# A change to a kernel

A Trainium2 kernel in raw Bass. Each change is traced through the code before it is run; then its result is given, and at the end why.

## The inputs

From the reference program:

~~~python
D_MODEL = 2048
BATCH = 1
SEQ = 256
DEPTH = 2
HEAD_DIM = 128
DN_HEADS = 6
DN_CONV = 4
DN_CHUNK = 64
POOL_WINDOWS = (2, 4, 8, 16)
POOL_GROUPS = 4
POOL_GROUP_DIM = 128
SWA_HEADS = 6
SWA_KV_HEADS = 2
SWA_WINDOW = 128
SWA_BLOCK = 128
ROPE_THETA = 10000.0
D_FF = 5632
FFN_CONV = 3
NORM_EPS = 1e-6
DN_W = DN_HEADS * HEAD_DIM
POOL_W = POOL_GROUPS * POOL_GROUP_DIM
SWA_W = SWA_HEADS * HEAD_DIM
SWA_KV_W = SWA_KV_HEADS * HEAD_DIM
MIX_W = DN_W + POOL_W + SWA_W
IN_SIZES = (3 * DN_W, DN_W, DN_HEADS, DN_HEADS, POOL_W, SWA_W, SWA_KV_W, SWA_KV_W)
IN_W = int(sum(IN_SIZES))
IN_OFFSETS = tuple(int(v) for v in np.cumsum(IN_SIZES)[:-1])
kernel_name = "hybrid_parallel_heads_deltanet_pool_swa"
_drawn_inputs = setup_inputs
def setup_inputs(seed: int = 0) -> dict:
    key = jax.random.key(seed)
    ks = jax.random.split(key, 24)
    f32 = jnp.float32
    def nrm(k, shape, scale):
        return jax.random.normal(k, shape, f32) * scale
    def gain(k, shape):
        return 1.0 + 0.02 * jax.random.normal(k, shape, f32)
    x = jax.random.normal(ks[0], (BATCH, SEQ, D_MODEL), f32)
    offs = jax.random.randint(ks[1], (BATCH, 1), 0, 1024)
    positions = (offs + jnp.arange(SEQ)[None, :]).astype(jnp.int32)
    dt = jnp.exp(jax.random.uniform(ks[2], (DEPTH, DN_HEADS), f32, math.log(1e-3), math.log(1e-1)))
    return {
        "x": x,
        "positions": positions,
        "norm_mix_pre": gain(ks[3], (DEPTH, D_MODEL)),
        "w_in": nrm(ks[4], (DEPTH, D_MODEL, IN_W), D_MODEL ** -0.5),
        "dn_conv_w": nrm(ks[5], (DEPTH, DN_CONV, 3 * DN_W), DN_CONV ** -0.5),
        "dn_a_log": jnp.log(jax.random.uniform(ks[6], (DEPTH, DN_HEADS), f32, 1.0, 16.0)),
        "dn_dt_bias": dt + jnp.log(-jnp.expm1(-dt)),
        "dn_norm_w": gain(ks[7], (DEPTH, HEAD_DIM)),
        "pool_w": nrm(ks[8], (DEPTH, POOL_GROUPS, POOL_GROUP_DIM, POOL_GROUP_DIM), POOL_GROUP_DIM ** -0.5),
        "pool_scale": gain(ks[9], (DEPTH, POOL_W)),
        "swa_sinks": nrm(ks[10], (DEPTH, SWA_HEADS), 1.0),
        "w_out": nrm(ks[11], (DEPTH, MIX_W, D_MODEL), MIX_W ** -0.5),
        "norm_mix_post": gain(ks[12], (DEPTH, D_MODEL)),
        "norm_ffn_pre": gain(ks[13], (DEPTH, D_MODEL)),
        "ffn_w_up": nrm(ks[14], (DEPTH, D_MODEL, 2 * D_FF), D_MODEL ** -0.5),
        "ffn_conv_w": nrm(ks[15], (DEPTH, FFN_CONV, 2 * D_FF), FFN_CONV ** -0.5),
        "ffn_conv_b": nrm(ks[16], (DEPTH, 2 * D_FF), 0.01),
        "ffn_w_down": nrm(ks[17], (DEPTH, D_FF, D_MODEL), D_FF ** -0.5),
        "norm_ffn_post": gain(ks[18], (DEPTH, D_MODEL)),
    }
def setup_inputs(seed=0):
    import zlib
    import numpy as np
    out = dict(_drawn_inputs(seed))
    spreads = {}
    factors = {'dn_norm_w': 3.948, 'pool_scale': 3.342, 'ffn_conv_b': 4.825, 'norm_ffn_post': 3.385}
    for name, (base, spread) in spreads.items():
        noise = np.random.default_rng([zlib.crc32(name.encode()), seed]).standard_normal(out[name].shape)
        drawn = base * np.exp(spread * noise) if base else spread * noise
        out[name] = jnp.asarray(drawn.astype(out[name].dtype))
    for name, factor in factors.items():
        out[name] = (out[name] * factor).astype(out[name].dtype)
    return out
~~~

## The kernel

This version passes the check below. Parts that the changes do not touch are left out, as marked.

~~~python
from contextlib import ExitStack
import concourse.bass as bass
import itertools
import numpy as np
from concourse import mybir
F32 = mybir.dt.float32
F32R = mybir.dt.float32r
I32 = mybir.dt.int32
ALU = mybir.AluOpType
ACT = mybir.ActivationFunctionType
AX = mybir.AxisListType
P = 128
D = 2048
T = 256
TT = T // P
KT = D // P
DEPTH = 2
HD = 128
DN_H = 6
DN_TILES = 3 * DN_H
DN_TAPS = 4
CH = 64
# ... lines 23 to 39 left out
NBA = 2 * DN_H
GW_ALL = KT * NBA + P - NBA
N_IN, N_OUT, N_UP, N_DOWN = 20, KT // 2, 2 * FT // 2, FT // 2
# ... lines 43 to 62 left out
TURNED = tuple([(a, 0), (b, 0)] + [(bank, n) for bank in rest for n in range(2)]
# ... lines 64 to 72 left out
R_PRE, R_FFN, R_DNC, R_PS = 0, KT, 2 * KT, 2 * KT + DN_TAPS * DN_TILES
# ... lines 74 to 85 left out
def constants():
    c = np.zeros((P, C_ALL), np.float32)
    i, j = np.arange(P)[:, None], np.arange(P)[None, :]
    same = (i // CH) == (j // CH)
# ... lines 90 to 103 left out
def trunk(nc, a, out):
    with ExitStack() as ctx:
        def sb(name, shape, dt=F32):
            return ctx.enter_context(nc.sbuf_tensor(name, shape, dt))
        used = {}
        def sem(name):
            if name not in used:
                used[name] = ctx.enter_context(nc.semaphore(name))
            return used[name]
        x = sb("x", [P, TT, D])
        h_both = sb("h_both", [P, KT, 2, T], F32R)
        h_hi, h_lo = h_both[:, :, 0, :], h_both[:, :, 1, :]
        raw = sb("raw", [P, 2, 4096])
        w_hi = sb("w_hi", [P, 5, 1024], F32R)
        w_lo = sb("w_lo", [P, 5, 1024], F32R)
        gw = sb("gw", [P, GW_ALL])
        gw_hi = sb("gw_hi", [P, GW_ALL], F32R)
        gw_lo = sb("gw_lo", [P, GW_ALL], F32R)
        gate_rows = sb("gate_rows", [P, T])
        act_t = sb("act_t", [P, FT, T])
        scr = sb("scratch", [P, 18, 512])
        const = sb("const", [P, C_ALL])
        cos_t = sb("cos_t", [P, T])
        sin_t = sb("sin_t", [P, T])
        par_all = sb("par", [P, DEPTH, R_ALL])
        pool_w = sb("pool_w", [P, NPOOL, P])
        heads_all = sb("heads", [P, DEPTH, 3, DN_H])
        small = sb("small", [P, 64])
        gate = sb("gate", [P, 7, DN_H, TT])
        gate_g = sb("gate_g", [P, 7, 4])
        gtmp = sb("gtmp", [P, 4, DN_H, TT])
        ba = sb("ba", [P, TT, NBA])
        vec = sb("vec", [P, 11, 4])
        soft = sb("soft", [P, 4, REP, 2])
        mhalf = sb("mhalf", [P, 16])
        inv_rms = sb("inv_rms", [P, T])
        scaled = sb("scaled", [P, 2, 2, T])
        gate_half = scaled[:, 0, 0, :]
        ps = ctx.enter_context(nc.psum_tensor("ps", [P, 8, 512], F32))
        ident = const[:, C_ID:C_ID + P]
        upper = const[:, C_U:C_U + P]
        lower = const[:, C_LS:C_LS + P]
        block = const[:, C_BD:C_BD + P]
        inv_pair = inv_rms[:].unsqueeze(1).broadcast_to([P, 2, T])
        h_tok = scr[:, 0:8, :].rearrange("p a (b n) -> p (a b n)", b=1).rearrange("p (t d) -> p t d", t=TT)
# ... lines 149 to 151 left out
        half = scr[:, 0:2, :].rearrange("p a (b n) -> p a b n", b=2)
        summed = scr[:, 2:4, :].rearrange("p a (b n) -> p a b n", b=2)
        (q_s, k_s, v_s, z_s, attn, _, _, kbeg, kdec, vb, pw, resid, u_m, e1, e2, vs, gb, eg_row) = (
            scr[:, i, :] for i in range(18))
        inv, o_m, low_m = v_s, e1, e1
        v_new, state = vs[:, 0:256], vs[:, 256:512]
        wq = scr[:, 5:7, :].rearrange("p a (m n) -> p (a m) n", m=2).rearrange("p m (c n) -> p m c n", c=4)
        w_of, qd_of = wq[:, :, 0:4:3, :], wq[:, :, 1:3, :]
        RESID_BANKS, STEP_BANKS = (3, 2), (6, 5)
        def chunk(ap, c):
            return mats(ap)[CH * c:CH * (c + 1), :, CH * c:CH * (c + 1)]
        def places(i, c):
            n = (5 - 2 * c) * CH
            flat_scr = scr[:, :, :].rearrange("p a n -> p (a n)")[:, i * 512 + CH * c:i * 512 + CH * c + 2 * n]
            return flat_scr.rearrange("p (h b n) -> p h b n", h=2, n=CH)[:, :, 0:3:2, :]
        def halves(ap):
            return ap.rearrange("p (m c n) -> p m c n", m=4, c=2)
# ... lines 169 to 178 left out
        def mats(ap):
            return ap.rearrange("p (m n) -> p m n", m=4)
# ... lines 181 to 189 left out
        hi_done, lo_done, sub_used = sem("hi_done"), sem("lo_done"), sem("sub_used")
        def at(l):
            return slice(l, l + 1)
# ... lines 193 to 213 left out
        GATE_BANK, RMS_BANK = 2, 6
# ... lines 215 to 245 left out
        def swa_act(act, l, kv, more, last, begin):
            v = l * SWA_KV + kv + 1
            act.wait_ge(sem("v_turned"), v)
            act.activation(v_tok, ps[:, 2, 0:T], ACT.Copy).then_inc(sem("v_tok_ready"), 1)
# ... lines 250 to 260 left out
            for i in range(REP):
                ins = act.activation(prob_t[:, i, :], ps[:, 5 + i, 0:3 * P], ACT.Copy)
# ... lines 263 to 281 left out
        def delta_act(act, l, g, more, begin, ahead, last=False):
# ... lines 283 to 302 left out
            for k in range(5):
                act.wait_ge(sem("residual"), 5 * v - 4 + k)
                for c in range(2):
                    act.activation(chunk(resid, c), chunk(ps[:, RESID_BANKS[c], :], c),
                                   ACT.Copy).then_inc(sem("resid_copied"), 1)
# ... lines 308 to 313 left out
            act.activation(u_m, ps[:, 5, :], ACT.Copy).then_inc(sem("u_copied"), 1)
# ... lines 315 to 325 left out
            for c in range(2):
                r = slice(CH * (1 - c), CH * (2 - c))
                act.activation(o_m[r, :], ps[r, state_bank(c), :], ACT.Copy).then_inc(sem("o_copied"), 1)
# ... lines 329 to 353 left out
        def rope_dve(dve, l, kv):
# ... lines 355 to 364 left out
            dve.tensor_tensor(roped, roped, rope_x, ALU.add).then_inc(sem("roped"), 1)
        def swa_dve(dve, l, kv, more, finish, taps):
# ... lines 367 to 379 left out
            dve.tensor_tensor(soft[:, 2], sinks, soft[:, 0], ALU.subtract)
# ... lines 381 to 384 left out
            dve.tensor_tensor(soft[:, 3], soft[:, 3], soft[:, 2], ALU.add)
# ... lines 386 to 388 left out
            for b, sl in ((0, slice(0, P)), (1, slice(P, 3 * P))):
# ... lines 390 to 405 left out
        def delta_dve(dve, l, g, more, finish, taps, windowed=None, second=3):
# ... lines 407 to 412 left out
            dve.tensor_copy(mats(gb), over(G)).then_inc(sem("g_spread"), 1)
            dve.wait_ge(sem("k_squared"), v)
            dve.tensor_reduce(vec[:, 1, :], mats(e2), AX.X, ALU.add)
            dve.tensor_tensor(vec[:, 6, :], BETA, EG, ALU.mult)
            dve.drain()
            dve.tensor_scalar(vec[:, 1, :], vec[:, 1, :], EPS, None, ALU.add)
            dve.drain().then_inc(sem("k_ms"), 1)
            more(0)
            dve.tensor_tensor(mats(kdec), mats(ps[:, 3, :]), over(KD), ALU.mult)
# ... lines 422 to 428 left out
            dve.tensor_tensor(mats(kbeg), mats(ps[:, 3, :]), over(vec[:, 6, :]), ALU.mult)
            dve.wait_ge(sem("kv_turned"), 2 * v)
            dve.tensor_tensor(mats(vb), mats(ps[:, 4, :]), over(vec[:, 7, :]), ALU.mult)
            dve.drain().then_inc(sem("scaled"), 1)
            more(1)
            dve.wait_ge(sem("gc_rows"), v)
            dve.tensor_tensor(mats(gb), mats(ps[:, 2, :]), over(GC), ALU.subtract)
# ... lines 436 to 439 left out
            dve.tensor_scalar(vec[:, 4, :], ps[:, 5, 0:4], -2.0 * EPS * HD, EPS * EPS * HD, ALU.mult, ALU.add)
            more(2)
            dve.wait_ge(sem("decayed"), v)
            for m in range(4):
                em = mats(e1)[:, m, :]
                dve.scalar_tensor_tensor(em, em, vec[:, 10, m:m + 1], lower, ALU.mult, ALU.mult)
            dve.drain()
            dve.wait_ge(sem("kk_done"), v)
            dve.tensor_tensor(pw, ps[:, 6, :], e1, ALU.mult).then_inc(sem("n_ready"), 1)
            dve.drain()
            dve.tensor_tensor(mats(low_m), ident.unsqueeze(1).broadcast_to([P, 4, P]), mats(pw), ALU.subtract)
            dve.wait_ge(sem("n_turned"), v)
            dve.tensor_tensor(mats(inv), mats(ps[:, 5, :]), ident.unsqueeze(1).broadcast_to([P, 4, P]),
                              ALU.add).then_inc(sem("inv_ready"), 2)
            more(3)
            finish(0)
            dve.tensor_tensor(mats(e2), mats(e2), upper.unsqueeze(1).broadcast_to([P, 4, P]), ALU.mult)
            dve.wait_ge(sem("eg_spread"), v)
            dve.tensor_tensor(qd_of, halves(q_s), halves(eg_row), ALU.mult)
            for k in range(5):
# ... lines 460 to 463 left out
                for c in range(2):
                    dve.scalar_tensor_tensor(chunk(inv, c), chunk(inv, c), 2.0, chunk(ps[:, STEP_BANKS[c], :], c),
                                             ALU.mult, ALU.subtract).then_inc(sem("inv_ready"), 1)
                dve.drain()
                if k == 0:
                    dve.drain()
                    dve.wait_ge(sem("qk_done"), v)
                    dve.tensor_tensor(attn, ps[:, 7, :], e2, ALU.mult).then_inc(sem("attn_ready"), 1)
                if k == second:
                    finish(1)
            more(9)
            taps(1)
            dve.memset(state, 0.0)
            more(10)
            dve.wait_ge(sem("w_done"), v)
            dve.tensor_copy(w_of, ps[:, 7, :].rearrange("p (m c n) -> p m c n", m=4, c=2))
            dve.drain().then_inc(sem("state_ready"), 2)
            finish(2)
            dve.wait_ge(sem("u_copied"), v)
            for n in range(4):
                t, c = n // 2, n % 2
                for h in range(2):
                    m, b = 2 * h + t, c ^ h
                    r = slice(CH * b, CH * (b + 1))
                    dve.wait_ge(sem("ws_done"), 8 * v - 7 + 2 * n + h)
                    dve.tensor_tensor(v_new[r, h * P:(h + 1) * P], mats(u_m)[r, m, :],
                                      mats(ps[r, state_bank(b), :])[:, m, :],
                                      ALU.subtract).then_inc(sem("v_new_ready"), 1)
# ... lines 492 to 497 left out
                if n < 3:
                    for h in range(2):
                        dve.wait_ge(sem("state_add"), 6 * v - 5 + 2 * n + h)
                        sh = state[:, h * P:(h + 1) * P]
                        dve.scalar_tensor_tensor(sh, sh, gate_g[:, 5 + (c ^ h), 2 * h + t:2 * h + t + 1],
                                                 ps[:, 3 + 4 * h, 0:P], ALU.mult,
                                                 ALU.add).then_inc(sem("state_ready"), 1)
# ... lines 505 to 509 left out
            dve.tensor_reduce(vec[:, 8, :], mats(e2), AX.X, ALU.add)
            dve.drain()
            dve.scalar_tensor_tensor(vec[:, 8, :], vec[:, 8, :], 1.0 / HD, vec[:, 4, :], ALU.mult, ALU.add)
# ... lines 513 to 516 left out
            dve.tensor_tensor(mats(o_m), mats(o_m), over(vec[:, 9, :]), ALU.mult).then_inc(sem("o_ready"), 1)
# ... lines 518 to 528 left out
        def gates_pe(pe, l):
            pe.wait_ge(sem("gate_g_ready"), l + 1)
            gm = gate[:, 0].rearrange("p h t -> p (h t)")
            chunk0, chunk1 = (block[:, CH * c:CH * c + 1].broadcast_to([P, P]) for c in range(2))
# ... lines 533 to 535 left out
        def swa_pe(pe, l, kv, more):
# ... lines 537 to 558 left out
            for i in range(REP):
                bank, c = 3 + i // 2, (i % 2) * T
                pt = prob_t[:, i, :]
                pe.matmul(ps[:, bank, c:c + P], v_tok[:, 0:P], pt[:, 0:P], start=i != 1, stop=True,
                          skip_group_check=True)
                pe.matmul(ps[:, bank, c + P:c + T], v_tok[:, 0:P], pt[:, P:2 * P], start=False, stop=False,
                          skip_group_check=True)
                ins = pe.matmul(ps[:, bank, c + P:c + T], v_tok[:, P:T], pt[:, 2 * P:3 * P], start=False,
                                stop=True, skip_group_check=True)
# ... lines 568 to 574 left out
                                win[(g + 1) % 2][:, g, 16:], start=True, stop=True)
            ins.then_inc(sem("pool_mixed"), 1)
        def delta_pe(pe, l, g, more, fill, tail=None, begin=False):
            def four(bank, w, r):
                w, r = mats(w), mats(r)
                for m in range(4):
                    ins = pe.matmul(ps[:, bank, m * P:(m + 1) * P], w[:, m, :], r[:, m, :], start=True, stop=True)
                return ins
            def chunks(banks, w, r):
                for m in range(4):
                    for c in range(2):
                        ins = pe.matmul(chunk(ps[:, banks[c], :], c)[:, m, :], chunk(w, c)[:, m, :], chunk(r, c)[:, m, :],
                                        start=m == 0, stop=True, skip_group_check=True)
                return ins
            def turn(bank, src):
                for m in range(4):
                    ins = pe.transpose(ps[:, bank, m * P:(m + 1) * P], mats(src)[:, m, :], ident)
                return ins
            v = l * NG + g + 1
            def turn_kv(v):
                for i, src in enumerate((k_s, v_s)):
# ... lines 596 to 601 left out
            pe.wait_ge(sem("q_squared"), 2 * v)
            for m in range(4):
                pe.matmul(ps[:, 5, m:m + 1], mats(e1)[:, m, :], mhalf[:, 0:1], start=True, stop=True)
            pe.wait_ge(sem("g_spread"), v)
            for m in range(4):
                ins = pe.matmul(ps[:, 2, m * P:(m + 1) * P], mats(gb)[:, m, :], upper, start=True, stop=True)
            ins.then_inc(sem("gc_rows"), 1)
            four(6, k_s, k_s).then_inc(sem("kk_done"), 1)
            pe.wait_ge(sem("delta_out"), v)
            four(7, k_s, q_s).then_inc(sem("qk_done"), 1)
            more(fill["normed"])
            more(fill["products"])
            pe.wait_ge(sem("n_ready"), v)
            pe.wait_ge(sem("eg_spread"), v)
            turn(5, pw).then_inc(sem("n_turned"), 1)
            more(fill["n_turned"])
            for k in range(5):
                hold(pe, sem("inv_ready"), 12 * v - 10 + 2 * k)
                chunks(RESID_BANKS, inv, low_m).then_inc(sem("residual"), 1)
                more(fill["residual"][k])
                hold(pe, sem("resid_copied"), 10 * v - 8 + 2 * k)
                chunks(STEP_BANKS, resid, inv).then_inc(sem("inv_product"), 1)
                more(fill["step"][k])
            pe.wait_ge(sem("inv_ready"), 12 * v)
            pe.wait_ge(sem("attn_ready"), v)
            four(7, kbeg, inv).then_inc(sem("w_done"), 1)
            for m in range(4):
                for c in range(2):
                    r = slice(CH * c, CH * (c + 1))
                    ins = pe.matmul(ps[r, 5, m * P:(m + 1) * P], chunk(inv, c)[:, m, :], vb[r, m * P:(m + 1) * P],
                                    start=m == 0, stop=True, skip_group_check=True)
            ins.then_inc(sem("uw_done"), 1)
            more(fill["uw"])
            for n in range(4):
                t, c = n // 2, n % 2
                def rows_of(h):
                    return slice(CH * (c ^ h), CH * ((c ^ h) + 1))
                for h in range(2):
                    m, b = 2 * h + t, c ^ h
                    pe.wait_ge(sem("state_ready"), 8 * v - 7 + 2 * n + h)
                    pe.matmul(ps[:, state_bank(b), m * P:(m + 1) * P],
                              wq[:, m, 2 * b:2 * b + 2, :].rearrange("p c n -> p (c n)"),
                              state[:, h * P:(h + 1) * P], start=True, stop=False,
                              skip_group_check=True).then_inc(sem("ws_done"), 1)
# ... lines 646 to 653 left out
                for h in range(2):
                    m, b = 2 * h + t, c ^ h
                    cols = slice(m * P + CH * b, m * P + CH * (b + 1))
                    ins = pe.matmul(ps[rows_of(1 - h), state_bank(b), m * P:(m + 1) * P], attn[rows_of(h), cols],
                                    v_new[rows_of(h), h * P:(h + 1) * P], start=False, stop=True,
                                    skip_group_check=True)
# ... lines 660 to 672 left out
        def param_loads(l):
# ... lines 674 to 676 left out
            first = [(rows1[r:r + n, l, :], v[l]) for r, n, v in (
                (R_PRE, KT, a["norm_mix_pre"].rearrange("l (r c) -> l r c", c=P)),
                (R_FFN, KT, a["norm_ffn_pre"].rearrange("l (r c) -> l r c", c=P)),
# ... lines 680 to 689 left out
        def _(sp):
# ... lines 691 to 703 left out
            def pair(l, q, j, dst, src):
                sp.wait_ge(lo_done, l * SUBS + 8 * j + (4 * q if q < 3 else 4 * q + 4))
# ... lines 706 to 715 left out
            for l in range(DEPTH):
                sp.wait_ge(sem("mixed"), l + 1)
                if l == 0:
                    sp.dma_start(gw[:, 0:KT * NBA].rearrange("p (k n) -> p k n", n=NBA),
                                 w_in[0, :, :, COL_BA:COL_BA + NBA]).then_inc(sem("first_gw"), 16)
# ... lines 721 to 727 left out
                if l > 0:
                    sp.wait_ge(lo_done, (l - 1) * SUBS + 12)
                    sp.dma_start(gw[:, 0:KT * NBA].rearrange("p (k n) -> p k n", n=NBA),
                                 w_in[l, :, :, COL_BA:COL_BA + NBA]).then_inc(sem("gates_in"), 16)
# ... lines 732 to 739 left out
                for u in range(4 * N_OUT):
                    q, p, kind, xp = out_sub(u)
                    if p == 0:
                        sp.wait_ge(lo_done, l * SUBS + (4 * q + 4))
# ... lines 744 to 768 left out
        def _(pool):
# ... lines 770 to 778 left out
            def windows(l):
# ... lines 780 to 784 left out
                pool.tensor_tensor(win[1][:, :, 17:], tiles[:, :, 1:], tiles[:, :, 0:T - 1], ALU.add)
                pool.tensor_copy(win[1][:, :, 16:17], tiles[:, :, 0:1])
                for i in range(1, NPOOL):
                    src, dst = win[i % 2], win[(i + 1) % 2]
                    pool.drain()
                    pool.tensor_tensor(dst[:, i:, 16:], src[:, i:, 16:], src[:, i:, 16 - 2 ** i:16 + T - 2 ** i],
                                       ALU.add)
# ... lines 792 to 808 left out
        def _(act):
# ... lines 810 to 812 left out
            def hi_part(l, q, j, s):
# ... lines 814 to 817 left out
                act.activation(w_hi[:, own(q, s), :], raw_part(l, q, s), ACT.Copy).then_inc(hi_done, 1)
            def x_squares(l, f, t, c):
                wait_x(act, l, f, t, c)
                if c == 0:
                    act.drain()
                act.activation(squares[:, c, :], x[:, t, c * 512:(c + 1) * 512], ACT.Square,
                               accum_out=small[:, 8 + 4 * t + c:9 + 4 * t + c]).then_inc(sem("pre_sq"), 1)
            def gate_hi(l):
                act.wait_ge(sem("gates_in"), 16 * l)
                act.activation(gw_hi[:], gw[:], ACT.Copy).then_inc(hi_done, 4)
            def pre_norm(l, f, col, blocks=range(8), sums=True):
                later = {1: (0, 0), 2: (0, 1), 3: (0, 2), 4: (0, 3), 5: (1, 0), 6: (1, 1)}
                for b in blocks:
                    for k in (2 * b, 2 * b + 1):
                        if k < 2 or k % 2 == 0:
                            act.wait_ge(sem("h_turned"), turned_count(l, f, k))
                        act.activation(h_hi[:, k, :], turned(f, k), ACT.Copy,
                                       scale=par_all[:, l, col + k:col + k + 1]).then_inc(sem("h_hi_done"), 1)
# ... lines 836 to 840 left out
            def post_norm(l, f, hi_next):
                q_last = P_DOWN + N_DOWN - 1 if f else P_OUT + N_OUT - 1
                def square(t, c):
# ... lines 844 to 849 left out
                    bank = bank_of(f, t, c)
                    act.activation(squares[:, c, :], ps[:, bank, :], ACT.Square,
# ... lines 852 to 862 left out
            def x_hi(l, q, j, k, subs=None):
                act.wait_ge(sub_used, l * SUBS + 8 * j + (4 * q if subs is None else subs + 4))
                act.activation(h_hi[:, 2 * (q % 2):2 * (q % 2) + 2, :], act_t[:, bass.ds(k, 2), :],
                               ACT.Copy).then_inc(sem("x_hi_done"), 1)
            def out_x_hi(l, xp):
                act.activation(h_hi[:, 2 * xp:2 * xp + 2, :], act_t[:, OUT_TILES[xp]:OUT_TILES[xp] + 2, :],
                               ACT.Copy).then_inc(sem("x_hi_done"), 1)
# ... lines 870 to 877 left out
            act.nop().then_inc(hi_done, 4)
            for l in range(DEPTH):
                if l == 0:
                    for s in range(4):
# ... lines 882 to 884 left out
                            act.wait_ge(landed[1], 16)
                        act.activation(w_hi[:, own(1, s), :], raw[:, 1, s * 1024:(s + 1) * 1024],
                                       ACT.Copy).then_inc(hi_done, 1)
                        if s == 0:
                            act.wait_ge(sem("par_ready"), 1)
                        pre_norm(l, 0, R_PRE, (2 * s, 2 * s + 1), False)
                    act.wait_ge(sem("first_gw"), 16)
                    act.activation(gw_hi[:], gw[:], ACT.Copy).then_inc(sem("first_gw_hi"), 1)
                    for t in range(TT):
                        for c in range(4):
                            x_squares(l, 0, t, c)
                else:
                    pre_norm(l, 0, R_PRE)
                for q in range(2, P_GROUP + 1):
                    hi(l, q)
                    if q == 2:
                        act.wait_ge(sub_used, sub_count(l, 0))
                        act.activation(gate_half[0:NBA, :], ps[0:NBA, GATE_BANK, T:2 * T],
                                       ACT.Copy).then_inc(sem("gate_half"), 1)
                    if l == 0 and q == 3:
                        act.wait_ge(sem("angle_ready"), 1)
                        act.activation(sin_t[:], scr[:, 1, 0:T], ACT.Sin).then_inc(sem("sined"), 1)
                        act.activation(cos_t[:], scr[:, 1, 0:T], ACT.Sin, scale=0.5).then_inc(sem("sined"), 1)
                    if q == 4:
                        gates_act(act, l)
# ... lines 910 to 916 left out
                def conv_begin(q, tile, count):
                    act.wait_ge(sem("conv_scaled"), l * 9 + count)
                    for i in range(2):
                        ins = act.activation(act_t[:, bass.ds(tile + (T_QKV + i), 1), :].rearrange("p a n -> p (a n)"),
                                             scaled[:, q % 2, i, :], ACT.Copy,
# ... lines 922 to 960 left out
                def ffn_half(l, j, ab):
                    act.wait_ge(sub_used, sub_count(l, P_UP + ab, j))
                    act.activation(half[:, ab], up_pair(ab, T), ACT.Copy).then_inc(sem("half_out"), 1)
# ... lines 964 to 991 left out
        def _(dve):
# ... lines 993 to 995 left out
            def lo_part(l, q, j, s):
                dve.wait_ge(hi_done, l * SUBS + 8 * j + (4 * q + s + 1))
                dve.tensor_tensor(w_lo[:, own(q, s), :], raw_part(l, q, s),
                                  w_hi[:, own(q, s), :].bitcast(F32), ALU.subtract).then_inc(lo_done, 1)
            def mean(kind, l, f, t, ssq, ms):
                dve.tensor_reduce(small[:, ssq + 16 + t:ssq + 17 + t], small[:, ssq + 4 * t:ssq + 4 * t + 4], AX.X,
                                  ALU.add)
                dve.drain()
                dve.tensor_scalar(small[:, ms + t:ms + t + 1], small[:, ssq + 16 + t:ssq + 17 + t], 1.0 / D, EPS,
                                  ALU.mult, ALU.add).then_inc(sem(kind + "_ms"), 1)
            def pre_mean(l, f, t):
                dve.wait_ge(sem("pre_sq"), 16 * l + (8 * f + 4 * t + 4))
                mean("pre", l, f, t, 8, 48)
            def gate_lo(l):
                dve.wait_ge(hi_done, l * SUBS + 4)
                dve.tensor_tensor(gw_lo[:], gw[:], gw_hi[:].bitcast(F32), ALU.subtract).then_inc(lo_done, 4)
            def h_low(l, f, col, b):
                for k in (2 * b, 2 * b + 1):
                    dve.wait_ge(sem("h_hi_done"), 32 * l + (16 * f + (k if b == 0 else 2 * b + 1) + 1))
                    dve.scalar_tensor_tensor(h_lo[:, k, :], turned(f, k), par_all[:, l, col + k:col + k + 1],
                                             h_hi[:, k, :].bitcast(F32), ALU.mult,
                                             ALU.subtract).then_inc(sem("h_lo_done"), 1)
            def inverse_rms(l, f):
# ... lines 1019 to 1028 left out
            def update_first(l, f):
                dve.wait_ge(sem("post_rs"), 4 * l + (2 * f + 2))
                for i, name in enumerate(("x_first", "x_new1")):
                    xc = x[:, 1, 256 * i:256 * (i + 1)]
                    dve.scalar_tensor_tensor(xc, h_tok[:, 1, 256 * i:256 * (i + 1)], small[:, 45:46], xc,
                                             ALU.mult, ALU.add).then_inc(sem(name), 1)
            def update(l, f, t, c):
# ... lines 1036 to 1038 left out
                dve.scalar_tensor_tensor(xc, h_tok[:, t, c * 512:(c + 1) * 512], small[:, 44 + t:45 + t], xc,
                                         ALU.mult, ALU.add).then_inc(sem(f"x_new{t}"), 1)
            def norm_in(l, f, lo_next, late=lambda t, c: None):
                col = R_FFN if f else R_PRE
                for b in range(8):
# ... lines 1044 to 1046 left out
                    if b == 1:
                        late(1, 2)
                    if b == 2:
                        late(0, 3)
                    if b == 3:
                        late(1, 3)
                if l == 0 and f == 0:
                    dve.wait_ge(sem("first_gw_hi"), 1)
                    dve.tensor_tensor(gw_lo[:], gw[:], gw_hi[:].bitcast(F32), ALU.subtract).then_inc(sem("first_gw_lo"), 1)
                pre_mean(l, f, 0)
                pre_mean(l, f, 1)
            def norm_out(l, f, lo_next):
                lo_next(0)
                dve.wait_ge(sem("post_w_in"), 32 * l + 16 * (f + 1))
                for c in range(4):
                    weigh(l, f, 0, c)
                post_mean(l, f, 0)
# ... lines 1064 to 1068 left out
                dve.tensor_reduce(small[:, 21:22], small[:, 4:7], AX.X, ALU.add)
                dve.drain()
                dve.tensor_scalar(small[:, 21:22], small[:, 21:22], 1.0 / D, EPS, ALU.mult, ALU.add)
# ... lines 1072 to 1074 left out
                dve.scalar_tensor_tensor(small[:, 41:42], small[:, 7:8], 1.0 / D, small[:, 21:22], ALU.mult,
                                         ALU.add).then_inc(sem("post_ms"), 1)
# ... lines 1077 to 1098 left out
            def x_lo(l, q, j, k, f, m):
                dve.wait_ge(sem("x_hi_done"), l * (N_OUT + N_DOWN) + f * N_OUT + 2 * j + (m + 1))
                sl = slice(2 * (q % 2), 2 * (q % 2) + 2)
                dve.tensor_tensor(h_lo[:, sl, :], act_t[:, bass.ds(k, 2), :], h_hi[:, sl, :].bitcast(F32),
                                  ALU.subtract).then_inc(sem("x_lo_done"), 1)
            def out_x_lo(l, xp):
                dve.wait_ge(sem("x_hi_done"), l * (N_OUT + N_DOWN) + xp + 1)
                sl = slice(2 * xp, 2 * xp + 2)
                dve.tensor_tensor(h_lo[:, sl, :], act_t[:, OUT_TILES[xp]:OUT_TILES[xp] + 2, :], h_hi[:, sl, :].bitcast(F32),
                                  ALU.subtract).then_inc(sem("x_lo_done"), 1)
# ... lines 1109 to 1113 left out
            dve.memset(gw[:], 0.0).then_inc(sem("pad_set"), 1)
            dve.memset(small[:], 0.0)
            dve.drain().then_inc(lo_done, 12)
            for name, n in (("evacuated", 2), ("mixed", 1), ("hidden", 1), ("swa_out", 1), ("delta_out", 1), ("o_turned", 1)):
                dve.drain().then_inc(sem(name), n)
            def angles():
# ... lines 1120 to 1126 left out
                dve.tensor_scalar(turns, ang, 1.0 / (2 * np.pi), MAGIC, ALU.mult, ALU.add)
                dve.drain()
                dve.tensor_scalar(turns, turns, MAGIC, None, ALU.subtract)
                dve.drain()
                for part in TWO_PI:
                    dve.scalar_tensor_tensor(ang, turns, -part, ang, ALU.mult, ALU.add)
                    dve.drain()
                dve.tensor_scalar(ang, ang, PI_IN, -PI_IN, ALU.min, ALU.max).then_inc(sem("angle_ready"), 1)
            def turns_of():
# ... lines 1136 to 1139 left out
                dve.tensor_scalar(cos_t[:], cos_t[:], -2.0, 1.0, ALU.mult, ALU.add)
# ... lines 1141 to 1149 left out
            for l in range(DEPTH):
# ... lines 1151 to 1159 left out
                for i, (_, tile) in enumerate(HEAD):
                    lo(l, 2 + i)
                    if i == 0:
                        inverse_rms(l, 0)
                    copy_out(1 + i, tile)
                    if i == 0:
                        dve.wait_ge(sem("gate_half"), l + 1)
                        dve.tensor_tensor(gate_rows[0:NBA, :], ps[0:NBA, GATE_BANK, 0:T], gate_half[0:NBA, :], ALU.add)
                        dve.drain()
                        dve.tensor_tensor(gate_rows[0:NBA, :], gate_rows[0:NBA, :], inv_rms[0:NBA, :], ALU.mult)
                        dve.drain()
                        rows_in, rows_ex = (ap[0:NBA, :].rearrange("p (t c n) -> p t c n", t=TT, c=2)
                                            for ap in (gate_rows, gate_half))
                        for c in range(2):
# ... lines 1174 to 1180 left out
                    if i == 1:
# ... lines 1182 to 1184 left out
                        for h in range(2):
                            dve.tensor_copy(ba[:, :, h::2],
                                            ps[:, 7, 64 + h * TT * NBA:64 + (h + 1) * TT * NBA].rearrange(
# ... lines 1188 to 1199 left out
                def conv_scale(q, j):
                    dve.wait_ge(sub_used, sub_count(l, q, j))
                    dve.tensor_tensor(scaled[:, q % 2], rows(q), inv_pair, ALU.mult).then_inc(sem("evacuated"), 1)
                    dve.drain().then_inc(sem("conv_scaled"), 1)
                def conv_taps(q, j, tile, begun, some=(1, 2, 3)):
                    if 1 in some:
                        dve.wait_ge(sem("conv_begun"), l * 9 + begun)
                    for k in some:
                        if k > 1:
                            dve.drain()
                        for i in range(2):
                            y = act_t[:, bass.ds(tile + (T_QKV + i), 1), k:T].rearrange("p a n -> p (a n)")
                            tap = par_all[:, l, bass.ds(tile + (R_DNC + (3 - k) * DN_TILES + i), 1)]
                            ins = dve.scalar_tensor_tensor(y, scaled[:, q % 2, i, 0:T - k], tap, y,
                                                           ALU.mult, ALU.add)
# ... lines 1215 to 1241 left out
                def windowed():
                    dve.wait_ge(sem("pool_sums"), l + 1)
                    for g in range(NPOOL):
                        w = win[(g + 1) % 2][:, g, 16:]
                        dve.scalar_tensor_tensor(w, w, 1.0 / WINDOWS[g], act_t[:, T_POOL + g, :], ALU.mult,
                                                 ALU.subtract)
# ... lines 1248 to 1267 left out
                def taps(l, j, ab):
                    dve.wait_ge(sem("half_out"), l * N_UP + 2 * j + (ab + 1))
                    dve.tensor_tensor(summed[:, ab], up_pair(ab, 0), half[:, ab],
                                      ALU.add).then_inc(sem("evacuated"), 1)
# ... lines 1272 to 1313 left out
        def _(pe):
# ... lines 1315 to 1327 left out
            def up_high(q, s, kk, i):
                k, c = 4 * s + kk, 256 * kk + 128 * i
                pe.matmul(ps[:, up_bank(q - P_UP, i), :], w_hi[:, own(q, s), c:c + P],
                          h_both[:, k, :, :].rearrange("p a n -> p (a n)"), start=k == 0, stop=False,
                          skip_group_check=True)
            def up_low(q, s, kk, i):
                k, c = 4 * s + kk, 256 * kk + 128 * i
                return pe.matmul(ps[:, up_bank(q - P_UP, i), 0:T], w_lo[:, own(q, s), c:c + P], h_hi[:, k, :],
                                 start=False, stop=True, skip_group_check=True)
            def part_up(l, q, j, n, s):
                if s == 0:
                    pe.wait_ge(sem("evacuated"), l * A_PAIRS + 2 * j + (n + 1))
                pe.wait_ge(lo_done, l * SUBS + 8 * j + (4 * q + s + 9))
# ... lines 1341 to 1346 left out
            def both_tiles(q, s, kk):
                k = 4 * s + kk
                for i in range(2):
                    c = 256 * kk + 128 * i
                    ins = three(ps[:, q % 2, i * T:(i + 1) * T], w_hi[:, own(q, s), c:c + P], w_lo[:, own(q, s), c:c + P],
                                h_hi[:, k, :], h_lo[:, k, :], k == 0 and i == 0)
                return ins
            def quarter_a(l, q, j, n, s, kk):
                if kk == 0:
                    if s == 0:
                        pe.wait_ge(sem("evacuated"), l * A_PAIRS + 2 * j + (n + 1))
                    pe.wait_ge(lo_done, l * SUBS + 8 * j + (4 * q + s + 9))
# ... lines 1359 to 1395 left out
            def first_in(l):
                turn_two(l, 0)
                pe.wait_ge(sem("evacuated"), l * A_PAIRS + 2)
                for s in range(4):
                    pe.wait_ge(lo_done, l * SUBS + (s + 13))
# ... lines 1401 to 1406 left out
            def first_up(l):
                turn_two(l, 1)
                pe.wait_ge(sem("evacuated"), l * A_PAIRS + (N_IN + 1))
                for s in range(4):
                    pe.wait_ge(lo_done, l * SUBS + (4 * P_UP + s + 9))
# ... lines 1412 to 1424 left out
                                    ident, start=True, stop=True)
                ins.then_inc(sem("rms_spread"), 1)
            def gate_pair(l):
                if l == 0:
                    pe.wait_ge(sem("first_gw_lo"), 1)
                pe.wait_ge(lo_done, l * SUBS + 12)
                for k in range(KT):
                    c = slice(NBA * k, NBA * k + P)
                    pe.matmul(ps[:, GATE_BANK, :], gw_hi[:, c], h_both[:, k, :, :].rearrange("p a n -> p (a n)"),
                              start=k == 0, stop=False, skip_group_check=True)
                    ins = pe.matmul(ps[:, GATE_BANK, 0:T], gw_lo[:, c], h_hi[:, k, :], start=False, stop=k == KT - 1,
                                    skip_group_check=True)
                ins.then_inc(sub_used, 4)
            def gate_turn(l):
                pe.wait_ge(sem("evacuated"), l * A_PAIRS + 4)
                for t in range(TT):
                    pe.transpose(ps[:, 7, 64 + t * NBA:64 + (t + 1) * NBA],
                                 gate_rows[0:NBA, t * P:(t + 1) * P], ident[0:NBA, 0:NBA])
                for t in range(TT):
                    ins = pe.transpose(ps[:, 7, 64 + (TT + t) * NBA:64 + (TT + t + 1) * NBA],
                                       gate_half[0:NBA, t * P:(t + 1) * P], ident[0:NBA, 0:NBA])
                ins.then_inc(sem("gates_turned"), 1)
            def pair_b(l, q, j, m, f, first):
                pe.wait_ge(sem("x_lo_done"), l * (N_OUT + N_DOWN) + f * N_OUT + 2 * j + (m + 1))
                for s in range(4):
                    if first and f == 1 and s == 2:
                        hold(pe, sem("evacuated"), l * A_PAIRS + (N_IN + N_UP + 2))
                    pe.wait_ge(lo_done, l * SUBS + 8 * j + (4 * q + s + 9))
                    half, k = s // 2, 2 * (q % 2) + s % 2
                    for t in range(TT):
                        tok = slice(t * P, (t + 1) * P)
                        for c in range(2):
                            dst = ps[:, bank_of(1, t, 2 * half + c), :]
                            w, wl = (v[:, s, 512 * c:512 * (c + 1)] for v in (w_hi, w_lo))
                            ins = three(dst, h_hi[:, k, tok], h_lo[:, k, tok], w, wl, first and s % 2 == 0)
                    ins.then_inc(sub_used, 1)
            def out_tile(l, u, t, k, c, at_c):
                _, s, kind, xp = out_sub(u)
                tok, cols = slice(t * P, (t + 1) * P), slice(512 * at_c, 512 * (at_c + 1))
                return three(ps[:, bank_of(0, t, c), :], h_hi[:, 2 * xp + k, tok], h_lo[:, 2 * xp + k, tok],
                             w_hi[:, s, cols], w_lo[:, s, cols], xp == 0 and k == 0)
            def out_quarter(l, u, k, t):
                q, s, kind, xp = out_sub(u)
                if k == 0 and t == 0:
# ... lines 1469 to 1471 left out
                    pe.wait_ge(lo_done, l * SUBS + (4 * q + s + 9))
# ... lines 1473 to 1475 left out
            def out_rest(l):
                hold(pe, sem("pool_out"), l + 1)
                for u in range(N_SOON, 4 * N_OUT - 4):
# ... lines 1479 to 1485 left out
                    pe.wait_ge(lo_done, l * SUBS + (4 * q + s + 9))
# ... lines 1487 to 1492 left out
            def out_last(l):
                q = P_OUT + N_OUT - 1
                pe.wait_ge(sem("x_lo_done"), l * (N_OUT + N_DOWN) + N_OUT)
                for t in range(TT):
                    for c in range(4):
                        for k in range(2):
                            s, i = (k, c) if c < 2 else (c, k)
                            if t == 0 and (c == 0 or c > 1 and k == 0):
                                pe.wait_ge(lo_done, l * SUBS + (4 * q + s + 9))
# ... lines 1502 to 1506 left out
            def pair_b_last(l, q, j, m, f):
                pe.wait_ge(sem("x_lo_done"), l * (N_OUT + N_DOWN) + f * N_OUT + 2 * j + (m + 1))
                for t in range(TT):
                    tok = slice(t * P, (t + 1) * P)
                    for c in range(4):
                        for k in range(2):
                            s, at_c = 2 * (c // 2) + k, slice(512 * (c % 2), 512 * (c % 2 + 1))
                            if t == 0 and c % 2 == 0:
                                pe.wait_ge(lo_done, l * SUBS + 8 * j + (4 * q + s + 9))
                            kk = 2 * (q % 2) + k
                            ins = three(ps[:, bank_of(1, t, c), :], h_hi[:, kk, tok], h_lo[:, kk, tok],
# ... lines 1518 to 1606 left out
~~~

## The check

Each version is built for the chip and then run in the instruction-level simulator with its race detector on. The run must end, and the outputs must be finite and agree with the reference within bounds. A version can fail by a data race, a semaphore race, a deadlock, NaN or inf, wrong values, a read of memory that it has not written, or a refusal by the build. The simulator fills memory that was never written with NaN and refuses most reads of bytes that still belong to an earlier tile. The race detector takes semaphore waits and drains, with what follows from them, as order. Queue order serves between TensorE's matmuls and transposes, except in the row-tile case below; on another engine it does not order a compute instruction's write after an earlier compute instruction's read, whatever the distance. It also counts as data races, when nothing orders them, two engines on one PSUM bank and 32-partition quadrant, reads included; two matmuls from different row tiles of one tiling mode into one bank and quadrant; and two Pool instructions in which different Q7 cores both read or both write the same 16 partitions, the cores being counted from each operand's start partition. A wait on an engine's compute instruction covers its earlier compute instructions. Most reads of SBUF or PSUM bytes last written under another tensor's name are refused, padding included.

## Change 1, to the kernel above

~~~diff
--- before.py
+++ after.py
@@ -117,8 +117,8 @@
         w_hi = sb("w_hi", [P, 5, 1024], F32R)
         w_lo = sb("w_lo", [P, 5, 1024], F32R)
         gw = sb("gw", [P, GW_ALL])
-        gw_hi = sb("gw_hi", [P, GW_ALL], F32R)
-        gw_lo = sb("gw_lo", [P, GW_ALL], F32R)
+        gw_both = sb("gw_both", [P, 2, GW_ALL], F32R)
+        gw_hi, gw_lo = gw_both[:, 0, :], gw_both[:, 1, :]
         gate_rows = sb("gate_rows", [P, T])
         act_t = sb("act_t", [P, FT, T])
         scr = sb("scratch", [P, 18, 512])
@@ -138,7 +138,7 @@
         mhalf = sb("mhalf", [P, 16])
         inv_rms = sb("inv_rms", [P, T])
         scaled = sb("scaled", [P, 2, 2, T])
-        gate_half = scaled[:, 0, 0, :]
+        gate_half, gate_low = scaled[:, 0, 0, :], scaled[:, 0, 1, :]
         ps = ctx.enter_context(nc.psum_tensor("ps", [P, 8, 512], F32))
         ident = const[:, C_ID:C_ID + P]
         upper = const[:, C_U:C_U + P]
@@ -824,7 +824,7 @@
                                accum_out=small[:, 8 + 4 * t + c:9 + 4 * t + c]).then_inc(sem("pre_sq"), 1)
             def gate_hi(l):
                 act.wait_ge(sem("gates_in"), 16 * l)
-                act.activation(gw_hi[:], gw[:], ACT.Copy).then_inc(hi_done, 4)
+                act.activation(gw_hi, gw[:], ACT.Copy).then_inc(hi_done, 4)
             def pre_norm(l, f, col, blocks=range(8), sums=True):
                 later = {1: (0, 0), 2: (0, 1), 3: (0, 2), 4: (0, 3), 5: (1, 0), 6: (1, 1)}
                 for b in blocks:
@@ -889,7 +889,7 @@
                             act.wait_ge(sem("par_ready"), 1)
                         pre_norm(l, 0, R_PRE, (2 * s, 2 * s + 1), False)
                     act.wait_ge(sem("first_gw"), 16)
-                    act.activation(gw_hi[:], gw[:], ACT.Copy).then_inc(sem("first_gw_hi"), 1)
+                    act.activation(gw_hi, gw[:], ACT.Copy).then_inc(sem("first_gw_hi"), 1)
                     for t in range(TT):
                         for c in range(4):
                             x_squares(l, 0, t, c)
@@ -899,7 +899,8 @@
                     hi(l, q)
                     if q == 2:
                         act.wait_ge(sub_used, sub_count(l, 0))
-                        act.activation(gate_half[0:NBA, :], ps[0:NBA, GATE_BANK, T:2 * T],
+                        act.activation(gate_half[0:NBA, :], ps[0:NBA, GATE_BANK, T:2 * T], ACT.Copy)
+                        act.activation(gate_low[0:NBA, :], ps[CH:CH + NBA, GATE_BANK, 0:T],
                                        ACT.Copy).then_inc(sem("gate_half"), 1)
                     if l == 0 and q == 3:
                         act.wait_ge(sem("angle_ready"), 1)
@@ -1008,7 +1009,7 @@
                 mean("pre", l, f, t, 8, 48)
             def gate_lo(l):
                 dve.wait_ge(hi_done, l * SUBS + 4)
-                dve.tensor_tensor(gw_lo[:], gw[:], gw_hi[:].bitcast(F32), ALU.subtract).then_inc(lo_done, 4)
+                dve.tensor_tensor(gw_lo, gw[:], gw_hi.bitcast(F32), ALU.subtract).then_inc(lo_done, 4)
             def h_low(l, f, col, b):
                 for k in (2 * b, 2 * b + 1):
                     dve.wait_ge(sem("h_hi_done"), 32 * l + (16 * f + (k if b == 0 else 2 * b + 1) + 1))
@@ -1052,7 +1053,7 @@
                         late(1, 3)
                 if l == 0 and f == 0:
                     dve.wait_ge(sem("first_gw_hi"), 1)
-                    dve.tensor_tensor(gw_lo[:], gw[:], gw_hi[:].bitcast(F32), ALU.subtract).then_inc(sem("first_gw_lo"), 1)
+                    dve.tensor_tensor(gw_lo, gw[:], gw_hi.bitcast(F32), ALU.subtract).then_inc(sem("first_gw_lo"), 1)
                 pre_mean(l, f, 0)
                 pre_mean(l, f, 1)
             def norm_out(l, f, lo_next):
@@ -1164,6 +1165,8 @@
                     copy_out(1 + i, tile)
                     if i == 0:
                         dve.wait_ge(sem("gate_half"), l + 1)
+                        dve.tensor_tensor(gate_half[0:NBA, :], gate_half[0:NBA, :], gate_low[0:NBA, :], ALU.add)
+                        dve.drain()
                         dve.tensor_tensor(gate_rows[0:NBA, :], ps[0:NBA, GATE_BANK, 0:T], gate_half[0:NBA, :], ALU.add)
                         dve.drain()
                         dve.tensor_tensor(gate_rows[0:NBA, :], gate_rows[0:NBA, :], inv_rms[0:NBA, :], ALU.mult)
@@ -1429,11 +1432,9 @@
                     pe.wait_ge(sem("first_gw_lo"), 1)
                 pe.wait_ge(lo_done, l * SUBS + 12)
                 for k in range(KT):
-                    c = slice(NBA * k, NBA * k + P)
-                    pe.matmul(ps[:, GATE_BANK, :], gw_hi[:, c], h_both[:, k, :, :].rearrange("p a n -> p (a n)"),
-                              start=k == 0, stop=False, skip_group_check=True)
-                    ins = pe.matmul(ps[:, GATE_BANK, 0:T], gw_lo[:, c], h_hi[:, k, :], start=False, stop=k == KT - 1,
-                                    skip_group_check=True)
+                    both = gw_both[:, :, NBA * k:NBA * k + CH]
+                    ins = pe.matmul(ps[:, GATE_BANK, :], both, h_both[:, k, :, :].rearrange("p a n -> p (a n)"),
+                                    start=k == 0, stop=k == KT - 1)
                 ins.then_inc(sub_used, 4)
             def gate_turn(l):
                 pe.wait_ge(sem("evacuated"), l * A_PAIRS + 4)
~~~

### Trace

1. Hunks in order.
   - Tensors `gw_hi` and `gw_lo` become halves of `gw_both` [P, 2, GW_ALL], F32R.
   - `gate_low = scaled[:, 0, 1, :]` is a new name.
   - `gate_hi` and the first-layer activation write the view `gw_hi`.
   - ACT at q == 2 loses the increment on its first copy and gains a second copy, from `ps[CH:CH + NBA, GATE_BANK, 0:T]` to `gate_low`, which carries `gate_half`.
   - Both DVE subtractions use the views, with `.bitcast` on a view.
   - DVE adds `gate_low` into `gate_half`, then drains.
   - `gate_pair` issues one matmul per k instead of two, without `skip_group_check`.

2. Shapes and space. NBA = 2*6 = 12, and GW_ALL = 16*12 + 128 - 12 = 308. The old pair took 2*308*4 = 2464 bytes per partition and `gw_both` takes the same, so nothing grows. `gate_low` lies inside the existing `scaled`.

3. Slices of the stationary operand, `gw_both[:, :, NBA * k:NBA * k + CH]`. For k = 0 the columns are 0..63, for k = 7 they are 84..147, for k = 15 they are 180..243. All lie under 308. Columns from 192 up are padding: `dve.memset(gw[:], 0.0)` fills all of `gw`, and the ACT copy and DVE subtraction cover all 308 columns of both halves. No byte is read unwritten.

4. Is the operand legal? It has dim 0 over 128 partitions, then steps [308, 64] and [1, 64], giving 128 columns. The later steps stay inside the 616-element row of `gw_both`, so the rule that partitions come from dim 0 alone holds. The output is [128, 512] fp32, 2 KiB, exactly bank 2. The moving operand has 512 columns, within the limit. The two free dims cannot merge, because 308 is not 64. The Trainium skill describes an operand as a start address with several step/count pairs up to 4-D, so the encoding holds it. Whether the builder takes a two-free-dim stationary operand outside DoubleRow is not shown by a printed line; no stated rule refuses it, and this remains the residual risk. Both operands are F32R, as before.

5. Does the arithmetic match? Stationary columns 0..63 are hi columns 12k.., and 64..127 are lo columns 12k... With the moving operand [h_hi | h_lo], rows 0..11 hold hi*h_hi in columns 0..255 and hi*h_lo in columns 256..511. Rows 64..75 hold lo*h_hi in columns 0..255. Lo*h_lo lands in rows 64..75, columns 256..511, which nobody in the changed code reads. The old code formed hi*h_hi + lo*h_hi in columns 0..T and hi*h_lo beyond. The new sum is `gate_half` (hi*h_lo) + `gate_low` (lo*h_hi), then plus `ps[0:NBA, GATE_BANK, 0:T]` (hi*h_hi). The three terms are the same and only the rounding order differs. Rows 12..63 carry other k's gates and are ignored.

6. Accumulation. k = 0 has `start` true and, by the PSUM page of the Trainium skill, clears the bits of the whole bank on the four quadrants written. k = 1..14 accumulate, and k = 15 has `stop` true. Could the group check now object? The old code set the flag on both matmuls, and the one that wrote columns T:2T had `stop=False` throughout. Now one group has one footprint, [128, 512], in every trip. It is opened at k = 0 and closed at k = 15, and the loop places nothing between. The reads come after the close. This question closes on `start=k == 0, stop=k == KT - 1`.

7. Waits for the weights. In layer 0, ACT writes `gw_hi` and increments `first_gw_hi`; DVE waits for it, writes `gw_lo` and increments `first_gw_lo`; PE waits for that. In layer 1, `gate_hi` adds 4 to `hi_done`, DVE waits `l * SUBS + 4` and adds 4 to `lo_done`, and PE waits `l * SUBS + 12`. The amounts are untouched. Hi and lo occupy disjoint bytes of the shared tensor, so the merge adds no overlap. Rewriting in layer 1 reaches the same halves whose last reader is layer 0's `gate_pair`, which still adds 4 to `sub_used` on its last matmul. PE completes matmuls in program order, so that increment covers all 16.

8. The new ACT read. `act.wait_ge(sub_used, sub_count(l, 0))` precedes both copies, so all matmuls of the group are done. The source starts at partition 64 with 12 partitions, in quadrant 2; the destination starts at partition 0. Are different start quadrants for input and output permitted? Each operand has its own start address, and the Vector page tracks input and output start quadrants separately; for ScalarE the Trainium skill states no prohibition. Both starts are multiples of 32. ACT may read PSUM and write SBUF.

9. Bank conflict. DVE's read of bank 2 follows `dve.wait_ge(sem("gate_half"), l + 1)`. That increment now sits on the second copy, and the wait covers the first copy as an earlier ACT instruction. ACT is therefore finished with bank 2 before DVE reads it. The count stays one per layer: 1, then 2. PE's later reuse of bank 2 that is ordered behind DVE's gate read is ordered behind both ACT reads too.

10. Ownership of `scaled[:, 0, 1, :]`. The printed users are `conv_scale`, which writes `scaled[:, q % 2]`, `conv_begin` on ACT and `conv_taps` on DVE. Within a layer, `conv_scale` runs on DVE after the HEAD loop, hence after the add that reads `gate_low` and the new `dve.drain()`. The WAR on DVE is thus closed by a drain, and the WAW against ACT by the `gate_half` wait. Across layers, does ACT's layer-1 write follow DVE's layer-0 taps of i = 1? Those precede that layer's mixing, FFN and norm on DVE, and ACT's copy follows layer-1 `sub_used`, whose matmuls wait on `lo_done` from layer-1 DVE work. A wait on later DVE work covers the taps. The left-out lines could hold other uses of `scaled`; nothing printed shows one.

11. The added DVE instruction works in place on `gate_half`, with both inputs at partition 0, so the quadrant hazard does not arise. The drain stands before the next `tensor_tensor` reads `gate_half`, closing the RAW. That instruction has one PSUM input only. Later writes to `rows_ex`, a view of `gate_half`, come after two more drains. PE's `gate_turn` reads `gate_half` after `evacuated`, and never `gate_low`.

12. View syntax. `gw_hi.bitcast(F32)` acts on an access pattern, as `h_hi[:, k, :].bitcast(F32)` does. No printed use of `gw_hi[:]` remains.

13. Weighing. No fault was found. The riskiest new access is ACT's write of `gate_low` in the shared `scaled`, closed by the `gate_half` wait together with the new drain. The unmergeable stationary pattern leaves some chance of a build refusal. The forecast is that this version passes.

Verdict before the run: it passes the check (chance of passing: 80 in 100).

### Result

The version was refused by the build.

~~~text
AssertionError: matmul: the stationary operand (lhsT) lowers to [[616, 128], [308, 2], [1, 64]], which must be a [K, M] pattern with exactly one free dimension (got 3 dims including the partition dim); slice or rearrange lhsT so its free dims merge (the compiler back end: "RHS AP can only have one free dimension")
  line 1605, in kernel: trunk(nc, aps, out)
  line 1316, in trunk: @blk.tensor
  line 1545, in _: gate_pair(l)
  line 1436, in gate_pair: ins = pe.matmul(ps[:, GATE_BANK, :], both, h_both[:, k, :, :].rearrange("p a n -> p (a n)"),
~~~

## Trying a fix

The message refuses the stationary operand `both`: its steps [308, 2] and [1, 64] cannot merge, and `lhsT` must have one free dimension. The change set this off with `gw_both[:, :, NBA * k:NBA * k + CH]`: lo begins 308 columns after hi. Step 4 saw this but let the general tensor encoding settle it. A repair must give one contiguous 128-column run with lo of the same k at a fixed distance that starts a quadrant. Distance 64 does not suit a gap-free packing, since 12 does not divide it; 96 is eight k of 12 columns. Runs of 96 hi and 96 lo columns alternate, so k starts at NBA * (k + 8 * (k // 8)). Lo lands on output partition 96. Three such pairs also keep written padding under the last slice. All four writers of the halves and the ACT read must follow.

~~~diff
--- before.py
+++ after.py
@@ -118,6 +118,8 @@
         w_lo = sb("w_lo", [P, 5, 1024], F32R)
         gw = sb("gw", [P, GW_ALL])
-        gw_both = sb("gw_both", [P, 2, GW_ALL], F32R)
-        gw_hi, gw_lo = gw_both[:, 0, :], gw_both[:, 1, :]
+        gw_both = sb("gw_both", [P, 6 * 8 * NBA], F32R)
+        gw_parts = gw_both[:, :].rearrange("p (g b n) -> p g b n", b=2, n=8 * NBA)
+        gw_hi, gw_lo = gw_parts[:, :, 0, :], gw_parts[:, :, 1, :]
+        gw_src = gw[:, 0:3 * 8 * NBA].rearrange("p (g n) -> p g n", n=8 * NBA)
         gate_rows = sb("gate_rows", [P, T])
         act_t = sb("act_t", [P, FT, T])
@@ -825,5 +827,5 @@
             def gate_hi(l):
                 act.wait_ge(sem("gates_in"), 16 * l)
-                act.activation(gw_hi, gw[:], ACT.Copy).then_inc(hi_done, 4)
+                act.activation(gw_hi, gw_src, ACT.Copy).then_inc(hi_done, 4)
             def pre_norm(l, f, col, blocks=range(8), sums=True):
                 later = {1: (0, 0), 2: (0, 1), 3: (0, 2), 4: (0, 3), 5: (1, 0), 6: (1, 1)}
@@ -890,5 +892,5 @@
                         pre_norm(l, 0, R_PRE, (2 * s, 2 * s + 1), False)
                     act.wait_ge(sem("first_gw"), 16)
-                    act.activation(gw_hi, gw[:], ACT.Copy).then_inc(sem("first_gw_hi"), 1)
+                    act.activation(gw_hi, gw_src, ACT.Copy).then_inc(sem("first_gw_hi"), 1)
                     for t in range(TT):
                         for c in range(4):
@@ -901,5 +903,5 @@
                         act.wait_ge(sub_used, sub_count(l, 0))
                         act.activation(gate_half[0:NBA, :], ps[0:NBA, GATE_BANK, T:2 * T], ACT.Copy)
-                        act.activation(gate_low[0:NBA, :], ps[CH:CH + NBA, GATE_BANK, 0:T],
+                        act.activation(gate_low[0:NBA, :], ps[8 * NBA:9 * NBA, GATE_BANK, 0:T],
                                        ACT.Copy).then_inc(sem("gate_half"), 1)
                     if l == 0 and q == 3:
@@ -1010,5 +1012,5 @@
             def gate_lo(l):
                 dve.wait_ge(hi_done, l * SUBS + 4)
-                dve.tensor_tensor(gw_lo, gw[:], gw_hi.bitcast(F32), ALU.subtract).then_inc(lo_done, 4)
+                dve.tensor_tensor(gw_lo, gw_src, gw_hi.bitcast(F32), ALU.subtract).then_inc(lo_done, 4)
             def h_low(l, f, col, b):
                 for k in (2 * b, 2 * b + 1):
@@ -1054,5 +1056,5 @@
                 if l == 0 and f == 0:
                     dve.wait_ge(sem("first_gw_hi"), 1)
-                    dve.tensor_tensor(gw_lo, gw[:], gw_hi.bitcast(F32), ALU.subtract).then_inc(sem("first_gw_lo"), 1)
+                    dve.tensor_tensor(gw_lo, gw_src, gw_hi.bitcast(F32), ALU.subtract).then_inc(sem("first_gw_lo"), 1)
                 pre_mean(l, f, 0)
                 pre_mean(l, f, 1)
@@ -1433,5 +1435,6 @@
                 pe.wait_ge(lo_done, l * SUBS + 12)
                 for k in range(KT):
-                    both = gw_both[:, :, NBA * k:NBA * k + CH]
+                    first = NBA * (k + 8 * (k // 8))
+                    both = gw_both[:, first:first + P]
                     ins = pe.matmul(ps[:, GATE_BANK, :], both, h_both[:, k, :, :].rearrange("p a n -> p (a n)"),
                                     start=k == 0, stop=k == KT - 1)
~~~

Each stationary slice is now one run of 128 columns. The last, for k = 15, covers 276 to 403 of 576, all written from the first 288 columns of `gw`, whose tail is zero. The tensor takes 2304 bytes per partition against 2464. ACT's source starts at partition 96 and holds 12 partitions. No semaphore count moves. The remaining risk is a left-out use of the old views or of `scaled`, which the refusal would have hidden. Chance of passing: 84 in 100.

The patched version passed the check.

The run confirms that the patch cures the fault: one matmul per k stays, with a mergeable operand, and the views, ACT source and sums pass; it was not run on a chip. It adds no wait and gives up only the plain hi and lo layout. "A repair must give one contiguous 128-column run" is too strong: the message asks for one free dimension, so 108 columns, hi through lo, would satisfy it.

## Why change 1 failed

The message supplies the deciding rule: the stationary operand is a [K, M] pattern with one free dimension. The Trainium skill's SBUF page describes operands with several step/count pairs, and that general form does not widen the limit on lhsT. Before the change each matmul of `gate_pair` took its weights from one tensor, as `gw_hi[:, c]` or `gw_lo[:, c]`, one contiguous run, so the distance between the halves never entered a pattern.

On a chip. The build refuses this version, so no program exists and nothing reaches a chip.

The trace in hindsight. Step 4 is the false step. It wrote the outer pair as [308, 64], where the count is 2. It noted that "308 is not 64", and then let the operand through: "so the encoding holds it" and "no stated rule refuses it". A general limit on operands was taken as permission for the stationary one, and silence was taken as consent. Step 13 kept the doubt but ranked the write of `gate_low` above it as the riskiest access.

The printed code pointed the other way. The state matmul flattens its weights explicitly, `wq[:, m, 2 * b:2 * b + 2, :].rearrange("p c n -> p (c n)")`, where the outer step of 64 does merge. Other printed stationary operands are likewise single runs, such as `w_hi[:, own(q, s), c:c + P]`. `both` was the only printed one with two free dims that cannot merge. That is a reason to doubt the operand, not a proof; the rule itself appears only in the message.

Step 5 is loose: output rows 12..63 would add up products of each k's activations with later k's weight columns, which are no gate's value. At k = 15 the stationary columns 12..63 are zero padding and add nothing. This had no effect, since those rows are ignored. Its sum of three terms is borne out by the patched version, which forms the same terms with lo read from another quadrant.

To carry over. When a change fuses two weight slices into one matmul, lower the stationary operand to its step/count list and check that its free dims merge into one; two halves of a wider tensor merge only if the distance between them equals the slice width. Where they do not, the weights can be laid out so that one run holds both.
